# A change to a kernel

A Trainium2 kernel in Tile. Each change is traced through the code before it is run; then its result is given, and at the end why.

## The inputs

From the reference program:

~~~python
D_MODEL = 2048
BATCH = 1
SEQ = 256
DEPTH = 1
GRID_W = 64
HEAD_DIM = 128
N_HEADS = D_MODEL // HEAD_DIM
N_HEADS_NA = N_HEADS // 4
N_HEADS_DIL = N_HEADS - N_HEADS_NA
W_NA = N_HEADS_NA * HEAD_DIM
W_DIL = N_HEADS_DIL * HEAD_DIM
NA_ROWS = 8
NA_COLS = 16
NA_QCOLS = 16
NA_KCOLS = NA_QCOLS + NA_COLS
DIL_PAIRS = ((128, 1), (512, 4), (2048, 16))
D_FF = 5632
PLE_DIM = 256
ROPE_THETA = 10000.0
EPS = 1e-6
NEG = -1e30
kernel_name = "hymba_style_na_dilated_macaron_encoder"
_drawn_inputs = setup_inputs
def setup_inputs(seed: int = 0) -> dict:
    key = jax.random.key(seed)
    ks = jax.random.split(key, 24)
    D = D_MODEL
    f32 = jnp.float32
    def nrm(k, shape, scale):
        return jax.random.normal(k, shape, f32) * scale
    def gain(k):
        return 1.0 + 0.05 * jax.random.normal(k, (DEPTH, D), f32)
    return {
        "x": nrm(ks[0], (BATCH, SEQ, D), 1.0),
        "p": nrm(ks[1], (DEPTH, BATCH, SEQ, PLE_DIM), 1.0),
        "ffn1_pre_g": gain(ks[2]),
        "ffn1_w_gate": nrm(ks[3], (DEPTH, D, D_FF), D ** -0.5),
        "ffn1_w_up": nrm(ks[4], (DEPTH, D, D_FF), D ** -0.5),
        "ffn1_w_down": nrm(ks[5], (DEPTH, D_FF, D), D_FF ** -0.5),
        "ffn1_post_g": gain(ks[6]),
        "mix_pre_g": gain(ks[7]),
        "w_qkv": nrm(ks[8], (DEPTH, D, 3 * D), D ** -0.5),
        "na_rpb": nrm(ks[9], (DEPTH, N_HEADS_NA, 2 * NA_ROWS - 1, 2 * NA_COLS - 1), 0.1),
        "out_g": gain(ks[10]),
        "w_o": nrm(ks[11], (DEPTH, D, D), D ** -0.5),
        "mix_post_g": gain(ks[12]),
        "ffn2_pre_g": gain(ks[13]),
        "ffn2_w_gate": nrm(ks[14], (DEPTH, D, D_FF), D ** -0.5),
        "ffn2_w_up": nrm(ks[15], (DEPTH, D, D_FF), D ** -0.5),
        "ffn2_w_down": nrm(ks[16], (DEPTH, D_FF, D), D_FF ** -0.5),
        "ffn2_post_g": gain(ks[17]),
        "ple_pre_g": gain(ks[18]),
        "w_ple_gate": nrm(ks[19], (DEPTH, D, D), D ** -0.5),
        "w_ple_proj": nrm(ks[20], (DEPTH, PLE_DIM, D), PLE_DIM ** -0.5),
        "ple_post_g": gain(ks[21]),
    }
def setup_inputs(seed=0):
    import zlib
    import numpy as np
    out = dict(_drawn_inputs(seed))
    spreads = {}
    factors = {'ffn2_pre_g': 2.84, 'ffn2_post_g': 4.12, 'ple_pre_g': 18.896, 'ple_post_g': 3.03}
    for name, (base, spread) in spreads.items():
        noise = np.random.default_rng([zlib.crc32(name.encode()), seed]).standard_normal(out[name].shape)
        drawn = base * np.exp(spread * noise) if base else spread * noise
        out[name] = __import__('jax').numpy.asarray(drawn.astype(out[name].dtype))
    for name, factor in factors.items():
        out[name] = (out[name] * factor).astype(out[name].dtype)
    return out
~~~

## The kernel

This version passes the check below.

~~~python
from contextlib import ExitStack
import concourse.bass as bass
import concourse.tile as tile
from concourse import mybir
from concourse.masks import make_identity
from concourse._compat import with_exitstack
F32 = mybir.dt.float32
F32R = mybir.dt.float32r
AF = mybir.ActivationFunctionType
ALU = mybir.AluOpType
AX = mybir.AxisListType
PSUM = bass.MemoryType.PSUM
P = 128
D = 2048
S = 256
NT = S // P
DFF = 5632
PLE = 256
HD = 128
GW = 64
NB = 512
KB = NB // P
EPS = 1e-6
FF_GROUPS = (4, 4, 3)
SUPER = 8
MID = 3
BIG = 3.0e38
@with_exitstack
def encoder_layer(ctx: ExitStack, tc: tile.TileContext, a: dict, out: bass.AP):
    nc = tc.nc
    const = ctx.enter_context(tc.tile_pool(name="const", bufs=1))
    resid = ctx.enter_context(tc.tile_pool(name="resid", bufs=1))
    acts = ctx.enter_context(tc.tile_pool(name="acts", bufs=1))
    wpool = ctx.enter_context(tc.tile_pool(name="wpool", bufs=3))
    gpool = ctx.enter_context(tc.tile_pool(name="gpool", bufs=3))
    work = ctx.enter_context(tc.tile_pool(name="work", bufs=2))
    small = ctx.enter_context(tc.tile_pool(name="small", bufs=4))
    ps_acc = ctx.enter_context(tc.tile_pool(name="ps_acc", bufs=4, space=PSUM))
    ps_tr = ctx.enter_context(tc.tile_pool(name="ps_tr", bufs=2, space=PSUM))
    ps_o = ctx.enter_context(tc.tile_pool(name="ps_o", bufs=2, space=PSUM))
    ident = const.tile([P, P], F32, name="ident")
    make_identity(nc, ident)
    mhalf = const.tile([P, 16], F32, name="mhalf")
    nc.gpsimd.memset(mhalf, -0.5)
    def load_pairs(w, r0, nk, c0, g):
        pairs = []
        for k0 in range(0, nk, 4):
            n = min(4, nk - k0)
            raw = wpool.tile([P, 4, NB], F32, name="raw", bufs=3)
            rows_ = w[r0 + k0 * P : r0 + (k0 + n) * P, c0 : c0 + NB]
            raw_loads.append(nc.sync.dma_start(raw[:, :n], rows_.rearrange("(k p) n -> p k n", p=P)))
            for j in range(0, n, 2):
                wh = wpool.tile([P, 2, NB], F32R, name="wh", bufs=7)
                wl = wpool.tile([P, 2, NB], F32R, name="wl", bufs=7)
                if g is None:
                    nc.scalar.copy(wh, raw[:, j : j + 2])
                    nc.vector.tensor_tensor(wl, raw[:, j : j + 2], wh.bitcast(F32), op=ALU.subtract)
                else:
                    for i in range(min(2, n - j)):
                        k = r0 // P + k0 + j + i
                        nc.scalar.activation(wh[:, i], raw[:, j + i], AF.Copy, scale=g[:, k : k + 1])
                        nc.vector.scalar_tensor_tensor(
                            wl[:, i], raw[:, j + i], g[:, k : k + 1], wh[:, i].bitcast(F32),
                            op0=ALU.mult, op1=ALU.subtract,
                        )
                pairs.append((wh, wl))
        return pairs
    later, raw_loads = [], []
    def product(
        acc, lhs, w, r0, c0, g=None, first=True, last=True, steps=None, ahead=None, mid=None, jobs=True
    ):
        nk = len(lhs)
        s0 = 0
        for n in steps or [nk % SUPER] * (nk % SUPER > 0) + [SUPER] * (nk // SUPER):
            if ahead is not None:
                ahead(s0)
            pairs = load_pairs(w, r0 + s0 * P, n, c0, g)
            for t in range(NT):
                tok = slice(t * P, (t + 1) * P)
                for k in range(n):
                    if mid is not None and t == NT - 1 and s0 + n == nk and k == n - MID:
                        mid()
                    wh, wl = pairs[k // 2]
                    xh, xl = lhs[s0 + k]
                    lead = first and s0 + k == 0
                    tail = last and s0 + k == nk - 1
                    nc.tensor.matmul(acc[t], xh[:, tok], wh[:, k % 2], start=lead, stop=False)
                    nc.tensor.matmul(acc[t], xl[:, tok], wh[:, k % 2], start=False, stop=False)
                    nc.tensor.matmul(acc[t], xh[:, tok], wl[:, k % 2], start=False, stop=tail)
            s0 += n
            if jobs:
                for job in later:
                    job()
                later.clear()
    def accs(name):
        return [ps_acc.tile([P, NB], F32, name=f"{name}{t}", tag="acc") for t in range(NT)]
    def gain(g, c0, name):
        t = gpool.tile([P, NB], F32, name=name, tag="gain")
        nc.sync.dma_start(t, bass.AP(tensor=g.tensor, offset=g.offset + c0, ap=[[0, P], [1, NB]]))
        return t
    def rsqrt_mean(v, n, scale):
        m = small.tile([P, 1], F32, name="m")
        r = small.tile([P, 1], F32, name="r", bufs=30)
        c = scale * scale
        nc.vector.tensor_reduce(m, v, axis=AX.X, op=ALU.add)
        nc.gpsimd.tensor_scalar(m, m, c / n, c * EPS, op0=ALU.mult, op1=ALU.add)
        nc.gpsimd.tensor_tensor(r, m, mhalf[:, :1], op=ALU.pow)
        return r
    def squares(x, acc_col):
        sq = work.tile([P, NB], F32, name="sq", tag="sq")
        nc.scalar.activation(sq, x, AF.Square, accum_out=acc_col)
    def transposed_split(x, hi, lo, t):
        tr = ps_tr.tile([P, KB, P], F32, name="tr", tag="tr")
        for k in range(KB):
            nc.tensor.transpose(tr[:, k], x[:, k * P : (k + 1) * P], ident)
        tok = slice(t * P, (t + 1) * P)
        nc.scalar.copy(hi[:, :, tok], tr)
        nc.vector.tensor_tensor(lo[:, :, tok], tr, hi[:, :, tok].bitcast(F32), op=ALU.subtract)
    def new_split(pool, name, bufs):
        hi = pool.tile([P, KB, S], F32R, name=f"{name}_h", tag=f"{name}_h", bufs=bufs)
        lo = pool.tile([P, KB, S], F32R, name=f"{name}_l", tag=f"{name}_l", bufs=bufs)
        return hi, lo
    def rows(blocks):
        return [(hi[:, k], lo[:, k]) for hi, lo in blocks for k in range(KB)]
    h = resid.tile([P, NT, D], F32, name="h")
    row_g = const.tile([P, 5, D // P], F32, name="row_g")
    nc.sync.dma_start(row_g, a["row_gT"].rearrange("p (i k) -> p i k", i=5))
    xT = a["xT"].rearrange("(k p) s -> p k s", p=P)
    x_blocks = [new_split(acts, "u", D // NB) for _ in range(D // NB)]
    def load_x(k):
        if k % 2:
            return
        hi, lo = (u[:, k % KB : k % KB + 2] for u in x_blocks[k // KB])
        xb = work.tile([P, 2, S], F32, name="xb", tag="hg")
        nc.sync.dma_start(xb, xT[:, k : k + 2])
        nc.scalar.copy(hi, xb)
        nc.vector.tensor_tensor(lo, xb, hi.bitcast(F32), op=ALU.subtract)
    def load_h(k):
        t = k // KB - NT
        if t < 0:
            return
        with tc.issue_after(raw_loads[-1].ins):
            nc.sync.dma_start(h[:, t], a["x"][t * P : (t + 1) * P])
    def prenorm_factor(t):
        ss = small.tile([P, D // NB], F32, name="ssh")
        for b in range(D // NB):
            squares(h[:, t, b * NB : (b + 1) * NB], ss[:, b : b + 1])
        return rsqrt_mean(ss, D, 1.0)
    def residual(fg, ssf, scale, blocks, rs):
        blocks += [new_split(acts, "u", D // NB) for _ in range(D // NB)]
        r = []
        for b0 in range(0, D // NB, 2):
            for t in range(NT):
                if b0 == 0:
                    r.append(rsqrt_mean(ssf[t], D, scale))
                for b in range(b0, b0 + 2):
                    cols = slice(b * NB, (b + 1) * NB)
                    nc.vector.scalar_tensor_tensor(
                        h[:, t, cols], fg[:, t, cols], r[t], h[:, t, cols], op0=ALU.mult, op1=ALU.add
                    )
                    transposed_split(h[:, t, cols], *blocks[b], t)
                yield
        later.append(lambda: rs.extend(prenorm_factor(t) for t in range(NT)))
    def square_sums():
        return [small.tile([P, D // NB], F32, name="ssf") for _ in range(NT)]
    def swiglu(pool, f, ssf, res, blocks, rs, g_pre, w_gate, w_up, w_down, g_post):
        lhs = rows(blocks)
        f0 = 0
        for gi, ng in enumerate(FF_GROUPS):
            hid = []
            for nb in range(f0, f0 + ng):
                gate, up = accs("gate"), accs("up")
                gs = []
                def gate_out():
                    for t in range(NT):
                        s = pool.tile([P, NB], F32, name="sig")
                        nc.scalar.activation(s, gate[t], AF.Sigmoid, scale=rs[t])
                        y = pool.tile([P, NB], F32, name="gs", bufs=3)
                        nc.vector.scalar_tensor_tensor(
                            y, gate[t], rs[t], s, op0=ALU.mult, op1=ALU.mult
                        )
                        gs.append(y)
                if rs is None:
                    steps = [1, 1] + [2] * 7
                    product(gate, lhs, w_gate, 0, nb * NB, g=g_pre, steps=steps, ahead=load_x)
                    product(up, lhs, w_up, 0, nb * NB, g=g_pre, steps=[4] * 4, ahead=load_h)
                    rs = [prenorm_factor(t) for t in range(NT)]
                    gate_out()
                else:
                    product(gate, lhs, w_gate, 0, nb * NB, g=g_pre)
                    gate_out()
                    product(up, lhs, w_up, 0, nb * NB, g=g_pre)
                split = new_split(pool, "hid", 4)
                for t in range(NT):
                    y = pool.tile([P, NB], F32, name="hm")
                    nc.vector.scalar_tensor_tensor(y, up[t], rs[t], gs[t], op0=ALU.mult, op1=ALU.mult)
                    later.append(lambda y=y, split=split, t=t: transposed_split(y, *split, t))
                hid.append(split)
            last = gi == len(FF_GROUPS) - 1
            hrows = rows(hid)
            for b in range(D // NB):
                gp = gain(g_post, b * NB, "g_post") if last else None
                acc = accs("down")
                def down_out(t):
                    f_t = f[:, t, b * NB : (b + 1) * NB]
                    if gi == 0:
                        nc.scalar.copy(f_t, acc[t])
                    else:
                        nc.vector.tensor_tensor(f_t, f_t, acc[t], op=ALU.add)
                    if last:
                        squares(f_t, ssf[t][:, b : b + 1])
                        nc.vector.tensor_tensor(f_t, f_t, gp, op=ALU.mult)
                def mid():
                    down_out(0)
                    if last and b == D // NB - 1:
                        next(res)
                product(acc, hrows, w_down, f0 * NB, b * NB, mid=mid)
                down_out(1)
            f0 += ng
    with tc.tile_pool(name="ffn1", bufs=2) as pool:
        f = pool.tile([P, NT, D], F32, name="f", bufs=1)
        ssf, u_blocks, u_rs = square_sums(), [], []
        res = residual(f, ssf, 2.0, u_blocks, u_rs)
        swiglu(
            pool, f, ssf, res, x_blocks, None, row_g[:, 0],
            a["ffn1_w_gate"], a["ffn1_w_up"], a["ffn1_w_down"], a["ffn1_post_g"],
        )
        list(res)
    rs = u_rs
    mix = ctx.enter_context(ExitStack())
    pool = mix.enter_context(tc.tile_pool(name="mix", bufs=1))
    with ExitStack() as att:
        mconst = att.enter_context(tc.tile_pool(name="mconst", bufs=1))
        attn = att.enter_context(tc.tile_pool(name="attn", bufs=1))
        dil_bias = mconst.tile([P, NT, S], F32, name="dil_bias")
        nc.sync.dma_start(dil_bias, a["dil_bias"].rearrange("(t p) k -> p t k", p=P))
        na_mask = attn.tile([P, NT, S], F32, name="na_mask", tag="y", bufs=2)
        nc.sync.dma_start(na_mask, a["na_mask"].rearrange("(t p) k -> p t k", p=P))
        na_bias = [
            pool.tile([P, KB, S], F32, name="na_bias", tag=f"hid_{x}", bufs=4) for x in "hl"
        ]
        for t in range(NT):
            nc.sync.dma_start(na_bias[t], a["na_bias"][t * P : (t + 1) * P].rearrange("p (h k) -> p h k", h=KB))
            mask = na_mask[:, t].unsqueeze(1).broadcast_to([P, KB, S])
            nc.vector.tensor_tensor(na_bias[t], na_bias[t], mask, op=ALU.add)
        rope = mconst.tile([P, NT, 2, HD], F32, name="rope")
        nc.sync.dma_start(rope, a["rope"].rearrange("(t p) c d -> p t c d", p=P))
        lhs = rows(u_blocks)
        rq = []
        def query_factor():
            for t in range(NT):
                r = small.tile([P, 1], F32, name="rq", bufs=2)
                nc.vector.tensor_scalar(r, rs[t], HD**-0.5, 0.0, op0=ALU.mult, op1=ALU.add)
                rq.append(r)
        later.append(query_factor)
        def heads_transposed(acc, fac, rotate, name):
            hi, lo = (attn.tile([P, KB, S], F32R, name=f"{name}_{x}") for x in "hl")
            def turn(y, t):
                tr = ps_tr.tile([P, KB, P], F32, name="tr", tag="tr")
                for k in range(KB):
                    nc.tensor.transpose(tr[:, k], y[:, k].rearrange("p a d -> p (a d)"), ident)
                tok = slice(t * P, (t + 1) * P)
                nc.scalar.copy(hi[:, :, tok], tr)
                nc.vector.tensor_tensor(lo[:, :, tok], tr, hi[:, :, tok].bitcast(F32), op=ALU.subtract)
            for t in range(NT):
                y = attn.tile([P, KB, 2, HD // 2], F32, name="y", tag="y", bufs=2)
                src = acc[t].rearrange("p (h a d) -> p h a d", a=2, d=HD // 2)
                if rotate:
                    z = work.tile([P, KB, 2, HD // 2], F32, name="z", tag="sq")
                    cos = rope[:, t, 0].unsqueeze(1).broadcast_to([P, KB, HD])
                    nsin = rope[:, t, 1, : HD // 2].unsqueeze(1).broadcast_to([P, KB, HD // 2])
                    sin = rope[:, t, 1, HD // 2 :].unsqueeze(1).broadcast_to([P, KB, HD // 2])
                    nc.vector.scalar_tensor_tensor(
                        y.rearrange("p h a d -> p h (a d)"), acc[t].rearrange("p (h d) -> p h d", d=HD),
                        fac[t], cos, op0=ALU.mult, op1=ALU.mult,
                    )
                    nc.vector.scalar_tensor_tensor(
                        z[:, :, 0], src[:, :, 1], fac[t], nsin, op0=ALU.mult, op1=ALU.mult
                    )
                    nc.vector.scalar_tensor_tensor(
                        z[:, :, 1], src[:, :, 0], fac[t], sin, op0=ALU.mult, op1=ALU.mult
                    )
                    nc.vector.tensor_tensor(y, y, z, op=ALU.add)
                else:
                    nc.scalar.activation(y, src, AF.Copy, scale=fac[t])
                later.append(lambda y=y, t=t: turn(y, t))
            return hi, lo
        def attend(qT, kT, v, bias, o_split):
            for t in range(NT):
                tok = slice(t * P, (t + 1) * P)
                o = ps_o.tile([P, KB, HD], F32, name="o")
                den = small.tile([P, KB], F32, name="den")
                for h0 in range(0, KB, 2):
                    sc = ps_tr.tile([P, 2, S], F32, name="sc", tag="tr")
                    pr = attn.tile([P, 2, S], F32, name="pr", bufs=2)
                    for j in range(2):
                        hh = h0 + j
                        for i, (x, y) in enumerate(((0, 0), (1, 0), (0, 1))):
                            nc.tensor.matmul(
                                sc[:, j], qT[x][:, hh, tok], kT[y][:, hh], start=i == 0, stop=i == 2
                            )
                    for j in range(2):
                        hh = h0 + j
                        sb = attn.tile([P, S], F32, name="sb", bufs=2)
                        nmax = small.tile([P, 1], F32, name="nmax")
                        nc.vector.tensor_tensor_reduce(
                            sb, sc[:, j], bias(t, hh), -1.0, BIG,
                            op0=ALU.add, op1=ALU.min, accum_out=nmax,
                        )
                        nc.scalar.activation(
                            pr[:, j], sb, AF.Exp, bias=nmax, scale=-1.0, accum_out=den[:, hh : hh + 1]
                        )
                    pt = ps_tr.tile([P, 2, NT, P], F32, name="pt", tag="tr")
                    for j in range(2):
                        for kt in range(NT):
                            nc.tensor.transpose(pt[:, j, kt], pr[:, j, kt * P : (kt + 1) * P], ident)
                    pts = attn.tile([P, 2, NT, P], F32, name="pts", bufs=2)
                    nc.scalar.copy(pts, pt)
                    for j in range(2):
                        hh = h0 + j
                        for kt in range(NT):
                            nc.tensor.matmul(
                                o[:, hh], pts[:, j, kt], v[:, kt, hh * HD : (hh + 1) * HD],
                                start=kt == 0, stop=kt == NT - 1,
                            )
                sq = work.tile([P, KB, HD], F32, name="sq", tag="sq")
                nc.scalar.activation(sq, o, AF.Square)
                ss = small.tile([P, KB], F32, name="sso")
                nc.vector.tensor_reduce(ss, sq, axis=AX.X, op=ALU.add)
                d2 = small.tile([P, KB], F32, name="d2")
                nc.vector.scalar_tensor_tensor(d2, den, HD * EPS, den, op0=ALU.mult, op1=ALU.mult)
                nc.vector.tensor_tensor(ss, ss, d2, op=ALU.add)
                nc.vector.tensor_scalar(ss, ss, 1.0 / HD, 0.0, op0=ALU.mult, op1=ALU.add)
                ro = small.tile([P, KB], F32, name="ro")
                nc.gpsimd.tensor_tensor(ro, ss, mhalf[:, :KB], op=ALU.pow)
                on = work.tile([P, KB, HD], F32, name="on", tag="hg")
                nc.vector.tensor_tensor(
                    on, o, ro.unsqueeze(2).broadcast_to([P, KB, HD]), op=ALU.mult
                )
                on = on.rearrange("p h d -> p (h d)")
                later.append(lambda on=on, t=t: transposed_split(on, *o_split, t))
        w_na, w_dil = 4 * HD, 12 * HD
        o_blocks = []
        for g in range(4):
            if g == 0:
                c = (0, w_na, 2 * w_na)
            else:
                c = tuple(3 * w_na + i * w_dil + (g - 1) * NB for i in range(3))
            acc = accs("q")
            product(acc, lhs, a["w_qkv"], 0, c[0], g=row_g[:, 1])
            qT = heads_transposed(acc, rq, g > 0, "qT")
            acc = accs("k")
            product(acc, lhs, a["w_qkv"], 0, c[1], g=row_g[:, 1])
            kT = heads_transposed(acc, rs, g > 0, "kT")
            acc = accs("v")
            product(acc, lhs, a["w_qkv"], 0, c[2], g=row_g[:, 1])
            v = attn.tile([P, NT, NB], F32, name="v")
            for t in range(NT):
                nc.scalar.activation(v[:, t], acc[t], AF.Copy, scale=rs[t])
            o_split = new_split(pool, "hid", 4)
            if g == 0:
                bias = lambda t, hh: na_bias[t][:, hh]
            else:
                bias = lambda t, hh: dil_bias[:, t]
            attend(qT, kT, v, bias, o_split)
            o_blocks.append(o_split)
    lhs = rows(o_blocks)
    pool2 = mix.enter_context(tc.tile_pool(name="mix_f", bufs=1))
    f = pool2.tile([P, NT, D], F32, name="f")
    ssf, u_blocks, rs = square_sums(), [], []
    res = residual(f, ssf, 1.0, u_blocks, rs)
    early = 12
    def mix_out(b, acc, t, gp):
        squares(acc[t], ssf[t][:, b : b + 1])
        nc.vector.tensor_tensor(f[:, t, b * NB : (b + 1) * NB], acc[t], gp, op=ALU.mult)
    started = []
    for b in range(2):
        acc = accs("mo")
        product(acc, lhs[:early], a["w_o"], 0, b * NB, g=row_g[:, 4], last=False, jobs=b > 0)
        started.append(acc)
    for b in range(D // NB):
        gp = gain(a["mix_post_g"], b * NB, "g_post")
        acc = started[b] if b < 2 else accs("mo")
        def mid():
            mix_out(b, acc, 0, gp)
            if b == D // NB - 1:
                next(res)
        k0 = early if b < 2 else 0
        product(acc, lhs[k0:], a["w_o"], k0 * P, b * NB, g=row_g[:, 4], first=k0 == 0, mid=mid)
        mix_out(b, acc, 1, gp)
    list(res)
    mix.close()
    ffn2 = ctx.enter_context(ExitStack())
    f_pool = ffn2.enter_context(tc.tile_pool(name="f2", bufs=1, side="right"))
    p_h = work.tile([P, PLE // P, S], F32R, name="p_h", tag="hg")
    p_l = work.tile([P, PLE // P, S], F32R, name="p_l", tag="hg")
    with tc.tile_pool(name="ffn2", bufs=2) as pool:
        pT = pool.tile([P, PLE // P, S], F32, name="pT", tag="hm")
        nc.sync.dma_start(pT, a["pT"].rearrange("(k p) s -> p k s", p=P))
        nc.scalar.copy(p_h, pT)
        nc.vector.tensor_tensor(p_l, pT, p_h.bitcast(F32), op=ALU.subtract)
        f = f_pool.tile([P, NT, D], F32, name="f")
        ssf, ple_blocks, ple_rs = square_sums(), [], []
        res = residual(f, ssf, 2.0, ple_blocks, ple_rs)
        swiglu(
            pool, f, ssf, res, u_blocks, rs, row_g[:, 2],
            a["ffn2_w_gate"], a["ffn2_w_up"], a["ffn2_w_down"], a["ffn2_post_g"],
        )
    pool = ctx.enter_context(tc.tile_pool(name="ple", bufs=1))
    p_rows = [(p_h[:, k], p_l[:, k]) for k in range(PLE // P)]
    pp = []
    for b in range(D // NB):
        acc = accs("pp")
        product(acc, p_rows, a["w_ple_proj"], 0, b * NB)
        for t in range(NT):
            y = pool.tile([P, NB], F32, name="pp", bufs=NT * D // NB)
            nc.scalar.copy(y, acc[t])
            pp.append(y)
    list(res)
    ffn2.close()
    rs = ple_rs
    lhs = rows(ple_blocks)
    z = pool.tile([P, NT, D], F32, name="z")
    ssz = square_sums()
    for b in range(D // NB):
        cols = slice(b * NB, (b + 1) * NB)
        gp = gain(a["ple_post_g"], b * NB, "g_post")
        acc = accs("pg")
        product(acc, lhs, a["w_ple_gate"], 0, b * NB, g=row_g[:, 3])
        for t in range(NT):
            s = pool.tile([P, NB], F32, name="sig", bufs=2)
            nc.scalar.activation(s, acc[t], AF.Sigmoid, scale=rs[t])
            nc.vector.tensor_tensor(s, s, pp[b * NT + t], op=ALU.mult)
            squares(s, ssz[t][:, b : b + 1])
            nc.vector.tensor_tensor(z[:, t, cols], s, gp, op=ALU.mult)
    for t in range(NT):
        r = rsqrt_mean(ssz[t], D, 1.0)
        for b in range(D // NB):
            cols = slice(b * NB, (b + 1) * NB)
            nc.vector.scalar_tensor_tensor(
                z[:, t, cols], z[:, t, cols], r, h[:, t, cols], op0=ALU.mult, op1=ALU.add
            )
            nc.sync.dma_start(out[t * P : (t + 1) * P, cols], z[:, t, cols])
def _shape_constants():
    import numpy as np
    inv = np.float32(10000.0) ** (-np.arange(0, HD, 2, dtype=np.float32) / np.float32(HD))
    ang = np.arange(S, dtype=np.float32)[:, None] * inv.astype(np.float32)[None, :]
    cos, sin = np.cos(ang).astype(np.float32), np.sin(ang).astype(np.float32)
    rope = np.stack([cos, cos, -sin, sin], axis=1).reshape(S, 2, HD)
    i, j = np.arange(S)[:, None], np.arange(S)[None, :]
    count = np.zeros((S, S), np.int64)
    for window, dil in ((128, 1), (512, 4), (2048, 16)):
        reach = window // (2 * dil)
        count += ((i - j) % dil == 0) & (np.abs(i // dil - j // dil) <= reach)
    dil_bias = np.where(count > 0, np.log(np.maximum(count, 1)), -1e30).astype(np.float32)
    qc, kc = np.arange(S)[:, None] % GW, np.arange(S)[None, :] % GW
    q0 = np.clip(qc - 8, 0, GW - 16)
    na_mask = np.where((kc >= q0) & (kc < q0 + 16), 0.0, -1e30).astype(np.float32)
    return {"rope": rope, "dil_bias": dil_bias, "na_mask": na_mask}
def _bias_rows(rpb):
    import numpy as np
    i, j = np.arange(S)[:, None], np.arange(S)[None, :]
    dr = j // GW - i // GW + 7
    dc = np.clip(j % GW - i % GW + 15, 0, 30)
    return rpb[:, dr, dc].transpose(1, 0, 2).reshape(S, -1)
_WEIGHTS = [
    "ffn1_w_gate", "ffn1_w_up", "ffn1_w_down", "w_qkv", "w_o",
    "ffn2_w_gate", "ffn2_w_up", "ffn2_w_down", "w_ple_gate", "w_ple_proj",
]
_ROW_GAINS = ["ffn1_pre_g", "mix_pre_g", "ffn2_pre_g", "ple_pre_g", "out_g"]
_GAINS = ["ffn1_post_g", "mix_post_g", "ffn2_post_g", "ple_post_g"]
def kernel(**inputs):
    import numpy as np
    import concourse.bacc as bacc
    from concourse.bass_utils import run_bass_kernel_spmd
    x = np.asarray(inputs["x"])[0]
    arrays = {
        "x": x,
        "xT": x.T,
        "pT": np.asarray(inputs["p"])[0, 0].T,
        "row_gT": np.concatenate(
            [np.asarray(inputs[n])[0].reshape(D // P, P).T for n in _ROW_GAINS], axis=1
        ),
        "na_bias": _bias_rows(np.asarray(inputs["na_rpb"])[0]),
    }
    for name in _WEIGHTS + _GAINS:
        arrays[name] = np.asarray(inputs[name])[0]
    arrays.update(_shape_constants())
    arrays = {k: np.ascontiguousarray(v) for k, v in arrays.items()}
    nc = bacc.Bacc("TRN2", target_bir_lowering=False, num_devices=1, dynamic_dma_scratch_size=2048)
    aps = {
        k: nc.dram_tensor(f"in_{k}", v.shape, mybir.dt.from_np(v.dtype), kind="ExternalInput").ap()
        for k, v in arrays.items()
    }
    out = nc.dram_tensor("out", (S, D), F32, kind="ExternalOutput").ap()
    with tile.TileContext(nc) as tc:
        encoder_layer(tc, aps, out)
    r = run_bass_kernel_spmd(nc, [{f"in_{k}": v for k, v in arrays.items()}], core_ids=[0])
    return r.results[0]["out"].reshape(1, S, D)
~~~

## The check

Each version is built for the chip and then run in the instruction-level simulator with its race detector on. The run must end, and the outputs must be finite and agree with the reference within bounds. A version can fail by a data race, a semaphore race, a deadlock, NaN or inf, wrong values, a read of memory that it has not written, or a refusal by the build. The simulator fills memory that was never written with NaN and refuses most reads of bytes that still belong to an earlier tile. Tile gives a tile its slot at its first write; tiles of one tag take their slots in the order in which the code first writes them, while other ready work may be reordered; a deadlock over slots is found when the kernel is built.

## Change 1, to the kernel above

~~~diff
--- before.py
+++ after.py
@@ -21,7 +21,7 @@
 NB = 512
 KB = NB // P
 EPS = 1e-6
-FF_GROUPS = (4, 4, 3)
+FF_GROUPS = (3, 3, 3, 2)
 SUPER = 8
 MID = 3
 BIG = 3.0e38
@@ -32,66 +32,122 @@
     resid = ctx.enter_context(tc.tile_pool(name="resid", bufs=1))
     acts = ctx.enter_context(tc.tile_pool(name="acts", bufs=1))
     wpool = ctx.enter_context(tc.tile_pool(name="wpool", bufs=3))
-    gpool = ctx.enter_context(tc.tile_pool(name="gpool", bufs=3))
+    gpool = ctx.enter_context(tc.tile_pool(name="gpool", bufs=1))
     work = ctx.enter_context(tc.tile_pool(name="work", bufs=2))
     small = ctx.enter_context(tc.tile_pool(name="small", bufs=4))
-    ps_acc = ctx.enter_context(tc.tile_pool(name="ps_acc", bufs=4, space=PSUM))
+    ps_acc = ctx.enter_context(tc.tile_pool(name="ps_acc", bufs=6, space=PSUM))
     ps_tr = ctx.enter_context(tc.tile_pool(name="ps_tr", bufs=2, space=PSUM))
-    ps_o = ctx.enter_context(tc.tile_pool(name="ps_o", bufs=2, space=PSUM))
     ident = const.tile([P, P], F32, name="ident")
     make_identity(nc, ident)
     mhalf = const.tile([P, 16], F32, name="mhalf")
     nc.gpsimd.memset(mhalf, -0.5)
-    def load_pairs(w, r0, nk, c0, g):
-        pairs = []
+    def load_rows(w, r0, n, c0):
+        raw = wpool.tile([P, 4, NB], F32, name="raw", bufs=4)
+        rows_ = w[r0 : r0 + n * P, c0 : c0 + NB]
+        raw_loads.append(nc.sync.dma_start(raw[:, :n], rows_.rearrange("(k p) n -> p k n", p=P)))
+        return raw
+    def split(raw):
+        n = raw.shape[1]
+        wh = wpool.tile([P, 2, NB], F32R, name="wh", bufs=6)
+        wl = wpool.tile([P, 2, NB], F32R, name="wl", bufs=6)
+        nc.scalar.copy(wh[:, :n], raw)
+        nc.vector.tensor_tensor(wl[:, :n], raw, wh[:, :n].bitcast(F32), op=ALU.subtract)
+        return [(wh[:, i], wl[:, i]) for i in range(n)]
+    def load_parts(w, r0, nk, c0):
+        parts = []
         for k0 in range(0, nk, 4):
             n = min(4, nk - k0)
-            raw = wpool.tile([P, 4, NB], F32, name="raw", bufs=3)
-            rows_ = w[r0 + k0 * P : r0 + (k0 + n) * P, c0 : c0 + NB]
-            raw_loads.append(nc.sync.dma_start(raw[:, :n], rows_.rearrange("(k p) n -> p k n", p=P)))
+            raw = load_rows(w, r0 + k0 * P, n, c0)
             for j in range(0, n, 2):
-                wh = wpool.tile([P, 2, NB], F32R, name="wh", bufs=7)
-                wl = wpool.tile([P, 2, NB], F32R, name="wl", bufs=7)
-                if g is None:
-                    nc.scalar.copy(wh, raw[:, j : j + 2])
-                    nc.vector.tensor_tensor(wl, raw[:, j : j + 2], wh.bitcast(F32), op=ALU.subtract)
-                else:
-                    for i in range(min(2, n - j)):
-                        k = r0 // P + k0 + j + i
-                        nc.scalar.activation(wh[:, i], raw[:, j + i], AF.Copy, scale=g[:, k : k + 1])
-                        nc.vector.scalar_tensor_tensor(
-                            wl[:, i], raw[:, j + i], g[:, k : k + 1], wh[:, i].bitcast(F32),
-                            op0=ALU.mult, op1=ALU.subtract,
-                        )
-                pairs.append((wh, wl))
-        return pairs
-    later, raw_loads = [], []
+                parts += split(raw[:, j : min(j + 2, n)])
+        return parts
+    def mac(acc, xs, parts, first=False, last=False):
+        for i, ((xh, xl), (wh, wl)) in enumerate(zip(xs, parts)):
+            lead, tail = first and i == 0, last and i == len(parts) - 1
+            nc.tensor.matmul(acc, xh, wh, start=lead, stop=False)
+            nc.tensor.matmul(acc, xl, wh, start=False, stop=False)
+            nc.tensor.matmul(acc, xh, wl, start=False, stop=tail)
+    def of_tile(lhs, t):
+        tok = slice(t * P, (t + 1) * P)
+        return [(hi[:, tok], lo[:, tok]) for hi, lo in lhs]
+    later, raw_loads, ffn_pool = [], [], [None]
     def product(
-        acc, lhs, w, r0, c0, g=None, first=True, last=True, steps=None, ahead=None, mid=None, jobs=True
+        acc, lhs, w, r0, c0, first=True, last=True, steps=None, ahead=None, mid=None, jobs=True
     ):
         nk = len(lhs)
         s0 = 0
         for n in steps or [nk % SUPER] * (nk % SUPER > 0) + [SUPER] * (nk // SUPER):
             if ahead is not None:
                 ahead(s0)
-            pairs = load_pairs(w, r0 + s0 * P, n, c0, g)
+            parts = load_parts(w, r0 + s0 * P, n, c0)
             for t in range(NT):
-                tok = slice(t * P, (t + 1) * P)
-                for k in range(n):
-                    if mid is not None and t == NT - 1 and s0 + n == nk and k == n - MID:
-                        mid()
-                    wh, wl = pairs[k // 2]
-                    xh, xl = lhs[s0 + k]
-                    lead = first and s0 + k == 0
-                    tail = last and s0 + k == nk - 1
-                    nc.tensor.matmul(acc[t], xh[:, tok], wh[:, k % 2], start=lead, stop=False)
-                    nc.tensor.matmul(acc[t], xl[:, tok], wh[:, k % 2], start=False, stop=False)
-                    nc.tensor.matmul(acc[t], xh[:, tok], wl[:, k % 2], start=False, stop=tail)
+                xs = of_tile(lhs[s0 : s0 + n], t)
+                lead, tail = first and s0 == 0, last and s0 + n == nk
+                cut = n - MID if mid is not None and t == NT - 1 and s0 + n == nk else 0
+                if cut > 0:
+                    mac(acc[t], xs[:cut], parts[:cut], first=lead)
+                    lead = False
+                if mid is not None and t == NT - 1 and s0 + n == nk:
+                    mid()
+                cut = max(cut, 0)
+                mac(acc[t], xs[cut:], parts[cut:], first=lead, last=tail)
             s0 += n
             if jobs:
-                for job in later:
-                    job()
-                later.clear()
+                run_later()
+    def run_later():
+        for job in later:
+            job()
+        later.clear()
+    def pair_product(lhs, sums, wa, ca, wb, cb):
+        a11, a12 = of_tile(lhs[:2], 0), of_tile(lhs[2:4], 0)
+        a22 = of_tile(lhs[2:4], 1)
+        s1, s2, s3, s4 = sums
+        nk = len(lhs)
+        def bank(x):
+            return ps_acc.tile([P, NB], F32, name=f"pair_{x}", tag="acc")
+        def part(name):
+            return ffn_pool[0].tile([P, NB], F32, name=name, tag="part", bufs=5)
+        def add(out_, x, y):
+            nc.vector.tensor_tensor(out_, x, y, op=ALU.add)
+        def rest(w, k, c, accs_, first=None, last=False):
+            parts = load_parts(w, k * P, 4, c)
+            for t, acc in accs_:
+                mac(acc, of_tile(lhs[k : k + 4], t), parts, first=first is acc, last=last)
+        ra, rb = load_rows(wa, 0, 4, ca), load_rows(wb, 0, 4, cb)
+        x = bank("x")
+        mac(x, a11, split(ra[:, :2]), first=True, last=True)
+        p1 = part("p1")
+        nc.scalar.copy(p1, x)
+        add(ra[:, :2], ra[:, :2], rb[:, :2])
+        z = bank("z")
+        mac(z, s1, split(ra[:, :2]), first=True, last=True)
+        r5 = part("r5")
+        nc.scalar.copy(r5, z)
+        v = bank("v")
+        rest(wb, 4, cb, [(1, v), (0, z)], first=v)
+        run_later()
+        add(ra[:, :2], ra[:, :2], rb[:, 2:])
+        mac(x, s2, split(ra[:, :2]), last=True)
+        w_ = part("w")
+        nc.scalar.copy(w_, x)
+        mac(z, s4, split(rb[:, 2:]))
+        add(rb[:, 2:], rb[:, :2], rb[:, 2:])
+        rest(wb, 8, cb, [(1, v), (0, z)])
+        mac(x, s3, split(rb[:, 2:]), last=True)
+        nc.vector.tensor_tensor(r5, r5, x, op=ALU.subtract)
+        y = bank("y")
+        mac(y, a12, split(ra[:, 2:]), first=True)
+        add(ra[:, :2], ra[:, :2], ra[:, 2:])
+        rest(wa, 4, ca, [(0, y), (1, x)])
+        mac(x, a22, split(ra[:, :2]))
+        rest(wb, 12, cb, [(1, v), (0, z)], last=True)
+        nc.vector.tensor_tensor(r5, r5, v, op=ALU.add)
+        nc.vector.tensor_tensor(w_, z, w_, op=ALU.subtract)
+        rest(wa, 8, ca, [(0, y), (1, x)])
+        rest(wa, 12, ca, [(0, y), (1, x)], last=True)
+        assert nk == 16
+        nc.vector.tensor_tensor(p1, y, p1, op=ALU.add)
+        return (p1, x), (w_, r5)
     def accs(name):
         return [ps_acc.tile([P, NB], F32, name=f"{name}{t}", tag="acc") for t in range(NT)]
     def gain(g, c0, name):
@@ -109,13 +165,33 @@
     def squares(x, acc_col):
         sq = work.tile([P, NB], F32, name="sq", tag="sq")
         nc.scalar.activation(sq, x, AF.Square, accum_out=acc_col)
-    def transposed_split(x, hi, lo, t):
+    def transposed_split(x, hi, lo, t, g=None, tag="hg"):
         tr = ps_tr.tile([P, KB, P], F32, name="tr", tag="tr")
         for k in range(KB):
             nc.tensor.transpose(tr[:, k], x[:, k * P : (k + 1) * P], ident)
         tok = slice(t * P, (t + 1) * P)
+        if g is not None:
+            y = work.tile([P, KB, P], F32, name="y_g", tag=tag)
+            nc.vector.tensor_tensor(y, tr, g.unsqueeze(2).broadcast_to([P, KB, P]), op=ALU.mult)
+            tr = y
         nc.scalar.copy(hi[:, :, tok], tr)
         nc.vector.tensor_tensor(lo[:, :, tok], tr, hi[:, :, tok].bitcast(F32), op=ALU.subtract)
+        return tr
+    def token_sums(a11, a12, a21, a22):
+        hi, lo = (
+            acts.tile([P, 2, 2, 2, P], F32R, name=f"sums_{x}", tag=f"sums_{x}") for x in "hl"
+        )
+        y = [work.tile([P, 2, 2, P], F32, name="y_s", tag="hg") for _ in range(2)]
+        nc.vector.tensor_tensor(y[0][:, 0], a21, a22, op=ALU.subtract)
+        nc.vector.tensor_tensor(y[0][:, 1], y[0][:, 0], a11, op=ALU.subtract)
+        nc.vector.tensor_tensor(y[1][:, 0], a11, a21, op=ALU.subtract)
+        nc.vector.tensor_tensor(y[1][:, 1], a12, y[0][:, 1], op=ALU.add)
+        for i in range(2):
+            nc.scalar.copy(hi[:, i], y[i])
+            nc.vector.tensor_tensor(lo[:, i], y[i], hi[:, i].bitcast(F32), op=ALU.subtract)
+        return [
+            [(hi[:, i, j, k], lo[:, i, j, k]) for k in range(2)] for i in range(2) for j in range(2)
+        ]
     def new_split(pool, name, bufs):
         hi = pool.tile([P, KB, S], F32R, name=f"{name}_h", tag=f"{name}_h", bufs=bufs)
         lo = pool.tile([P, KB, S], F32R, name=f"{name}_l", tag=f"{name}_l", bufs=bufs)
@@ -127,14 +203,20 @@
     nc.sync.dma_start(row_g, a["row_gT"].rearrange("p (i k) -> p i k", i=5))
     xT = a["xT"].rearrange("(k p) s -> p k s", p=P)
     x_blocks = [new_split(acts, "u", D // NB) for _ in range(D // NB)]
+    x_first = []
     def load_x(k):
         if k % 2:
             return
         hi, lo = (u[:, k % KB : k % KB + 2] for u in x_blocks[k // KB])
         xb = work.tile([P, 2, S], F32, name="xb", tag="hg")
         nc.sync.dma_start(xb, xT[:, k : k + 2])
-        nc.scalar.copy(hi, xb)
-        nc.vector.tensor_tensor(lo, xb, hi.bitcast(F32), op=ALU.subtract)
+        xg = work.tile([P, 2, S], F32, name="xg", tag="y0" if k < KB else "sq")
+        g = row_g[:, 0, k : k + 2]
+        nc.vector.tensor_tensor(xg, xb, g.unsqueeze(2).broadcast_to([P, 2, S]), op=ALU.mult)
+        nc.scalar.copy(hi, xg)
+        nc.vector.tensor_tensor(lo, xg, hi.bitcast(F32), op=ALU.subtract)
+        if k < KB:
+            x_first.append(xg)
     def load_h(k):
         t = k // KB - NT
         if t < 0:
@@ -146,9 +228,9 @@
         for b in range(D // NB):
             squares(h[:, t, b * NB : (b + 1) * NB], ss[:, b : b + 1])
         return rsqrt_mean(ss, D, 1.0)
-    def residual(fg, ssf, scale, blocks, rs):
+    def residual(fg, ssf, scale, blocks, rs, g, sums=None):
         blocks += [new_split(acts, "u", D // NB) for _ in range(D // NB)]
-        r = []
+        r, y0 = [], []
         for b0 in range(0, D // NB, 2):
             for t in range(NT):
                 if b0 == 0:
@@ -158,44 +240,56 @@
                     nc.vector.scalar_tensor_tensor(
                         h[:, t, cols], fg[:, t, cols], r[t], h[:, t, cols], op0=ALU.mult, op1=ALU.add
                     )
-                    transposed_split(h[:, t, cols], *blocks[b], t)
+                    y = transposed_split(
+                        h[:, t, cols], *blocks[b], t, g[:, b * KB : (b + 1) * KB],
+                        tag="y0" if b == 0 else "hg",
+                    )
+                    if b == 0:
+                        y0.append(y)
                 yield
+        if sums is not None:
+            later.append(lambda: sums.extend(token_sums(*(y[:, i : i + 2] for y in y0 for i in (0, 2)))))
         later.append(lambda: rs.extend(prenorm_factor(t) for t in range(NT)))
     def square_sums():
         return [small.tile([P, D // NB], F32, name="ssf") for _ in range(NT)]
-    def swiglu(pool, f, ssf, res, blocks, rs, g_pre, w_gate, w_up, w_down, g_post):
+    def swiglu(pool, f, ssf, res, blocks, rs, sums, w_gate, w_up, w_down, g_post):
         lhs = rows(blocks)
+        ffn_pool[0] = pool
         f0 = 0
+        def gated(x, t):
+            s = pool.tile([P, NB], F32, name="sig", bufs=1)
+            nc.scalar.activation(s, x, AF.Sigmoid, scale=rs[t])
+            y = pool.tile([P, NB], F32, name="gs", bufs=3)
+            nc.vector.scalar_tensor_tensor(y, x, rs[t], s, op0=ALU.mult, op1=ALU.mult)
+            return y
         for gi, ng in enumerate(FF_GROUPS):
             hid = []
             for nb in range(f0, f0 + ng):
-                gate, up = accs("gate"), accs("up")
-                gs = []
-                def gate_out():
-                    for t in range(NT):
-                        s = pool.tile([P, NB], F32, name="sig")
-                        nc.scalar.activation(s, gate[t], AF.Sigmoid, scale=rs[t])
-                        y = pool.tile([P, NB], F32, name="gs", bufs=3)
-                        nc.vector.scalar_tensor_tensor(
-                            y, gate[t], rs[t], s, op0=ALU.mult, op1=ALU.mult
-                        )
-                        gs.append(y)
-                if rs is None:
-                    steps = [1, 1] + [2] * 7
-                    product(gate, lhs, w_gate, 0, nb * NB, g=g_pre, steps=steps, ahead=load_x)
-                    product(up, lhs, w_up, 0, nb * NB, g=g_pre, steps=[4] * 4, ahead=load_h)
-                    rs = [prenorm_factor(t) for t in range(NT)]
-                    gate_out()
+                c0 = nb * NB
+                if nb > 0:
+                    gate, up = pair_product(lhs, sums, w_gate, c0, w_up, c0)
+                    gs = [gated(gate[t], t) for t in range(NT)]
                 else:
-                    product(gate, lhs, w_gate, 0, nb * NB, g=g_pre)
-                    gate_out()
-                    product(up, lhs, w_up, 0, nb * NB, g=g_pre)
-                split = new_split(pool, "hid", 4)
+                    gate, up = accs("gate"), accs("up")
+                    if rs is None:
+                        steps = [1, 1] + [2] * 7
+                        product(gate, lhs, w_gate, 0, c0, steps=steps, ahead=load_x)
+                        a1, a2 = x_first
+                        half = [slice(t * P, (t + 1) * P) for t in range(NT)]
+                        sums += token_sums(*(x[:, :, h_] for h_ in half for x in (a1, a2)))
+                        product(up, lhs, w_up, 0, c0, steps=[4] * 4, ahead=load_h)
+                        rs = [prenorm_factor(t) for t in range(NT)]
+                        gs = [gated(gate[t], t) for t in range(NT)]
+                    else:
+                        product(gate, lhs, w_gate, 0, c0)
+                        gs = [gated(gate[t], t) for t in range(NT)]
+                        product(up, lhs, w_up, 0, c0)
+                split_ = new_split(pool, "hid", 3)
                 for t in range(NT):
                     y = pool.tile([P, NB], F32, name="hm")
                     nc.vector.scalar_tensor_tensor(y, up[t], rs[t], gs[t], op0=ALU.mult, op1=ALU.mult)
-                    later.append(lambda y=y, split=split, t=t: transposed_split(y, *split, t))
-                hid.append(split)
+                    later.append(lambda y=y, s_=split_, t=t: transposed_split(y, *s_, t))
+                hid.append(split_)
             last = gi == len(FF_GROUPS) - 1
             hrows = rows(hid)
             for b in range(D // NB):
@@ -220,9 +314,9 @@
     with tc.tile_pool(name="ffn1", bufs=2) as pool:
         f = pool.tile([P, NT, D], F32, name="f", bufs=1)
         ssf, u_blocks, u_rs = square_sums(), [], []
-        res = residual(f, ssf, 2.0, u_blocks, u_rs)
+        res = residual(f, ssf, 2.0, u_blocks, u_rs, row_g[:, 1])
         swiglu(
-            pool, f, ssf, res, x_blocks, None, row_g[:, 0],
+            pool, f, ssf, res, x_blocks, None, [],
             a["ffn1_w_gate"], a["ffn1_w_up"], a["ffn1_w_down"], a["ffn1_post_g"],
         )
         list(res)
@@ -285,10 +379,10 @@
                     nc.scalar.activation(y, src, AF.Copy, scale=fac[t])
                 later.append(lambda y=y, t=t: turn(y, t))
             return hi, lo
-        def attend(qT, kT, v, bias, o_split):
+        def attend(qT, kT, v, bias, o_split, g):
             for t in range(NT):
                 tok = slice(t * P, (t + 1) * P)
-                o = ps_o.tile([P, KB, HD], F32, name="o")
+                o = ps_acc.tile([P, KB, HD], F32, name="o", tag="acc")
                 den = small.tile([P, KB], F32, name="den")
                 for h0 in range(0, KB, 2):
                     sc = ps_tr.tile([P, 2, S], F32, name="sc", tag="tr")
@@ -338,7 +432,7 @@
                     on, o, ro.unsqueeze(2).broadcast_to([P, KB, HD]), op=ALU.mult
                 )
                 on = on.rearrange("p h d -> p (h d)")
-                later.append(lambda on=on, t=t: transposed_split(on, *o_split, t))
+                later.append(lambda on=on, t=t: transposed_split(on, *o_split, t, g))
         w_na, w_dil = 4 * HD, 12 * HD
         o_blocks = []
         for g in range(4):
@@ -347,13 +441,13 @@
             else:
                 c = tuple(3 * w_na + i * w_dil + (g - 1) * NB for i in range(3))
             acc = accs("q")
-            product(acc, lhs, a["w_qkv"], 0, c[0], g=row_g[:, 1])
+            product(acc, lhs, a["w_qkv"], 0, c[0])
             qT = heads_transposed(acc, rq, g > 0, "qT")
             acc = accs("k")
-            product(acc, lhs, a["w_qkv"], 0, c[1], g=row_g[:, 1])
+            product(acc, lhs, a["w_qkv"], 0, c[1])
             kT = heads_transposed(acc, rs, g > 0, "kT")
             acc = accs("v")
-            product(acc, lhs, a["w_qkv"], 0, c[2], g=row_g[:, 1])
+            product(acc, lhs, a["w_qkv"], 0, c[2])
             v = attn.tile([P, NT, NB], F32, name="v")
             for t in range(NT):
                 nc.scalar.activation(v[:, t], acc[t], AF.Copy, scale=rs[t])
@@ -362,13 +456,13 @@
                 bias = lambda t, hh: na_bias[t][:, hh]
             else:
                 bias = lambda t, hh: dil_bias[:, t]
-            attend(qT, kT, v, bias, o_split)
+            attend(qT, kT, v, bias, o_split, row_g[:, 4, g * KB : (g + 1) * KB])
             o_blocks.append(o_split)
     lhs = rows(o_blocks)
     pool2 = mix.enter_context(tc.tile_pool(name="mix_f", bufs=1))
     f = pool2.tile([P, NT, D], F32, name="f")
-    ssf, u_blocks, rs = square_sums(), [], []
-    res = residual(f, ssf, 1.0, u_blocks, rs)
+    ssf, u_blocks, u_sums, rs = square_sums(), [], [], []
+    res = residual(f, ssf, 1.0, u_blocks, rs, row_g[:, 2], u_sums)
     early = 12
     def mix_out(b, acc, t, gp):
         squares(acc[t], ssf[t][:, b : b + 1])
@@ -376,7 +470,7 @@
     started = []
     for b in range(2):
         acc = accs("mo")
-        product(acc, lhs[:early], a["w_o"], 0, b * NB, g=row_g[:, 4], last=False, jobs=b > 0)
+        product(acc, lhs[:early], a["w_o"], 0, b * NB, last=False, jobs=b > 0)
         started.append(acc)
     for b in range(D // NB):
         gp = gain(a["mix_post_g"], b * NB, "g_post")
@@ -386,7 +480,7 @@
             if b == D // NB - 1:
                 next(res)
         k0 = early if b < 2 else 0
-        product(acc, lhs[k0:], a["w_o"], k0 * P, b * NB, g=row_g[:, 4], first=k0 == 0, mid=mid)
+        product(acc, lhs[k0:], a["w_o"], k0 * P, b * NB, first=k0 == 0, mid=mid)
         mix_out(b, acc, 1, gp)
     list(res)
     mix.close()
@@ -401,9 +495,9 @@
         nc.vector.tensor_tensor(p_l, pT, p_h.bitcast(F32), op=ALU.subtract)
         f = f_pool.tile([P, NT, D], F32, name="f")
         ssf, ple_blocks, ple_rs = square_sums(), [], []
-        res = residual(f, ssf, 2.0, ple_blocks, ple_rs)
+        res = residual(f, ssf, 2.0, ple_blocks, ple_rs, row_g[:, 3])
         swiglu(
-            pool, f, ssf, res, u_blocks, rs, row_g[:, 2],
+            pool, f, ssf, res, u_blocks, rs, u_sums,
             a["ffn2_w_gate"], a["ffn2_w_up"], a["ffn2_w_down"], a["ffn2_post_g"],
         )
     pool = ctx.enter_context(tc.tile_pool(name="ple", bufs=1))
@@ -426,7 +520,7 @@
         cols = slice(b * NB, (b + 1) * NB)
         gp = gain(a["ple_post_g"], b * NB, "g_post")
         acc = accs("pg")
-        product(acc, lhs, a["w_ple_gate"], 0, b * NB, g=row_g[:, 3])
+        product(acc, lhs, a["w_ple_gate"], 0, b * NB)
         for t in range(NT):
             s = pool.tile([P, NB], F32, name="sig", bufs=2)
             nc.scalar.activation(s, acc[t], AF.Sigmoid, scale=rs[t])
@@ -487,7 +581,7 @@
         arrays[name] = np.asarray(inputs[name])[0]
     arrays.update(_shape_constants())
     arrays = {k: np.ascontiguousarray(v) for k, v in arrays.items()}
-    nc = bacc.Bacc("TRN2", target_bir_lowering=False, num_devices=1, dynamic_dma_scratch_size=2048)
+    nc = bacc.Bacc("TRN2", target_bir_lowering=False, num_devices=1, dynamic_dma_scratch_size=512)
     aps = {
         k: nc.dram_tensor(f"in_{k}", v.shape, mybir.dt.from_np(v.dtype), kind="ExternalInput").ap()
         for k, v in arrays.items()
~~~

### Trace

**1. Hunks in order.**
- `FF_GROUPS` becomes `(3, 3, 3, 2)`.
- Pools: `gpool` bufs 1, `ps_acc` bufs 6, `ps_o` gone. `raw` has 4 slots, `wh`/`wl` 6 each.
- `load_pairs` becomes `load_rows`, `split`, `load_parts`, `mac`, `of_tile`. `product` is rebuilt on them and the row gains leave the weights.
- `pair_product`: seven half-products over k tiles 0-3, banks x, z, v, y, tag `part` with 5 slots.
- `transposed_split` takes `g` and writes `y_g` (tag `hg` or `y0`). `token_sums` writes `y_s` (tag `hg`, two tiles) and `sums_h`/`sums_l`.
- `load_x` adds `xg`. `residual` may queue `token_sums` in `later`. `swiglu` uses `pair_product` for nb > 0, with `hid` bufs 3.
- `attend` takes `o` from tag `acc`. Gain arguments leave the callers. DMA scratch falls from 2048 to 512.

**2. Algebra of `pair_product`.** Let b11 and b21 be the halves of `ra`, b12 and b22 those of `rb`. `token_sums` gives s1=a21-a22, s2=s1-a11, s3=a11-a21, s4=a12+s2.
- x = a11b11 + s2(b11+b12+b22) + s3(b12+b22) = a21b11 - a22(b11+b12+b22). Adding a22(b11+b12+b22+b21) gives a21b11 + a22b21, gate for token tile 1.
- `r5` = s1(b11+b12) - x (before the a22 term) + v, which is a21b12 + a22b22 plus the remainder, up for tile 1.
- `w_` = z - (P1+P6) = a11b12 + a12b22 plus the remainder, up for tile 0.
- `p1` + y is gate for tile 0.

The remainders at k=4, 8, 12 go to v and x for t=1, z and y for t=0. The returned order `(p1, x), (w_, r5)` matches. The values are right.

**3. PSUM flags and banks.** Does x keep its sum when `mac(x, s2, ...)` follows a matmul with stop=True? The Trainium skill's PSUM page says the last flag behaves as 0x0 and that the written bits stay until the next first matmul in the bank. Each of x, z, v, y has its own bank, so no other start clears its bits. Both `first=first is acc` and the default None give the right lead. ScalarE copies x and z between matmuls, and Tile orders such same-bank accesses. Six `acc` banks and two `tr` banks make 8. Flags and banks hold.

**4. Operands.** `tensor_tensor(y, tr, g broadcast)` has one PSUM input and one SBUF input on VectorE, and writes fp32 to SBUF. `tensor_tensor(w_, z, w_)` likewise has one PSUM input. `mac` slices are [P,128] by [P,512]. `split` on n=1 writes and reads only `wh[:, :1]`. All are legal.

**5. SBUF space in the attention phase.**
- h 16, acts 32+8, wpool 32+24+24, gpool 2, work 12: 150 KiB = 153600 B.
- const is 512+64+320 = 896 B. small has 64 buffers of 32 B = 2048 B.
- mix 32, mconst 4, attn 34 (y 4, qT 8, kT 8, v 4, pr 4, sb 2, pts 4): 70 KiB = 71680 B.
- The total is 228224 B. The active 229376 B less 512 leaves about 228,700 B, so about 500 B remain if the scratch argument counts bytes per partition.

The ffn phases need 62 KiB in place of 70. Space fits on the printed numbers.

**6. `hg` in the earlier phases.** In ffn1, `xb` tiles die after VectorE multiplies them, so the two `y_s` get slots. In attention, `on` for t=0 and t=1 fill both slots. `y_g` for t=0 then needs `on` t=0 released. That tile's only readers are its four transposes, which write `tr` before `y_g` is written. No circle forms.

**7. `hg` in ffn2.** Who holds the two slots? `p_h = work.tile(..., tag="hg")` and `p_l` are untouched by the diff, and `work` has bufs=2. They are written before `swiglu` and last read in `product(acc, p_rows, ...)`, after all of ffn2. The mix residual only queues `later.append(lambda: sums.extend(token_sums(...)))`, and nothing runs `later` between `list(res)` and the writes of `p_h` and `p_l`. The job runs after the first step of ffn2's nb=0 gate product. There `y = [work.tile(..., name="y_s", tag="hg") ...]` is third and fourth in line behind `p_h` and `p_l`.

**8. Can the release come anyway, since other ready work may be reordered?** The pp matmuls need no ffn2 data, but they need `acc` banks and `wh`/`wl` slots.
- At nb=1, `mac(z, s1, ...)` is the first write of bank z and needs `sums_h` and `sums_l`, hence `y_s`.
- pp's `acc` tiles are later tiles of tag `acc`, so their first write cannot pass that of z.
- The circle is: `y_s` waits for `p_h`; `p_h` waits for the pp matmuls; these wait for their turn in `acc`; that waits for z; z waits for s1; s1 waits for `y_s`.

No schedule opens it. The old code had no other `hg` user in ffn2, which is why holding both slots did no harm there.

**9. Residual at ffn2's end.** `y_g` for b=1 also asks for `hg` while `p_h` and `p_l` live. Here the pp products do not need that result, so this one alone would clear once pp has run.

**10. The group of two.** For nb 9 and 10 the down product has nk=8, so the steps are `[8]`. nb=9's transposes run inside nb=10's `pair_product`. nb=10's two jobs stay in `later` until `run_later()` after that only step. At b=0 the matmuls therefore read rows 4-7 of `hrows`, the `hid` tile of nb=10, before any line writes it. With groups of three the steps are [4, 8], and the jobs run before block 2 is read. This is a second certain fault, in both ffn1 and ffn2: a read of unwritten bytes. How the builder treats such a read is not shown.

**11. Other slots.** `part` takes three tiles per pair out of five. `gs` takes two of three. `hid` with 3 slots serves groups of at most three. `raw` is altered in place after its earlier `split` reads, an ordinary write-after-read. `gain` with one slot only serialises. `o` in tag `acc` needs one bank at a time beside the drained q, k, v banks. These hold.

**12. Weighing.** Two faults are certain: the slot circle on `hg` (steps 7, 8) and the unwritten `hid` tile (step 10). The first is found when the kernel is built. The second would show as NaN or a refused read only in a run, unless the builder rejects it while building. The forecast is a deadlock over slots, with the unwritten read as the nearest alternative.

Verdict before the run: it deadlocks (chance of passing: 2 in 100).

### Result

The version deadlocked.

~~~text
DeadlockException: Deadlock detected!
Tile g_post_13641 (needed by I-13642, InstDMACopy from kernel.py::155) is waiting for a slot of tag 'gain' of pool 'gpool' (bufs=1); all of that tag's slots are held by g_post_13547.
Tile y_s_8779 (needed by I-8781, InstTensorTensor from kernel.py::185) is waiting for a slot of tag 'hg' of pool 'work' (bufs=2); all of that tag's slots are held by p_h_8693, p_l_8694.
Tile raw_9240 (needed by I-9241, InstDMACopy from kernel.py::47) is waiting for a slot of tag 'raw' (without tag= or offset=, a tile's tag is its name) of pool 'wpool' (bufs=4); all of that tag's slots are held by raw_9035, raw_9037, raw_9139, raw_9196.
Tile wh_9145 (needed by I-9147, InstTensorCopy from kernel.py::53) is waiting for a slot of tag 'wh' (without tag= or offset=, a tile's tag is its name) of pool 'wpool' (bufs=6); all of that tag's slots are held by wh_9054, wh_9069, wh_9073, wh_9116, wh_9128, wh_9141.
If the tiles on a line above must be live at the same time, raise bufs= for their tag or give some of them another tag.
  line 590, in kernel: with tile.TileContext(nc) as tc:
~~~

## Trying a fix

Steps 7 and 8 found it: y_s_8779 waits for tag hg, both slots held by p_h_8693 and p_l_8694. They need slots outside hg; f_pool outlives the pp products. Step 10's unwritten hid read is mended too: the down product's first step must cover only KB rows.

~~~diff
--- before.py
+++ after.py
@@ -309,5 +309,5 @@
                     if last and b == D // NB - 1:
                         next(res)
-                product(acc, hrows, w_down, f0 * NB, b * NB, mid=mid)
+                product(acc, hrows, w_down, f0 * NB, b * NB, steps=[KB, len(hrows) - KB], mid=mid)
                 down_out(1)
             f0 += ng
@@ -487,6 +487,6 @@
     ffn2 = ctx.enter_context(ExitStack())
     f_pool = ffn2.enter_context(tc.tile_pool(name="f2", bufs=1, side="right"))
-    p_h = work.tile([P, PLE // P, S], F32R, name="p_h", tag="hg")
-    p_l = work.tile([P, PLE // P, S], F32R, name="p_l", tag="hg")
+    p_h = f_pool.tile([P, PLE // P, S], F32R, name="p_h")
+    p_l = f_pool.tile([P, PLE // P, S], F32R, name="p_l")
     with tc.tile_pool(name="ffn2", bufs=2) as pool:
         pT = pool.tile([P, PLE // P, S], F32, name="pT", tag="hm")
~~~

With p_h and p_l in f_pool, y_s has both hg slots. The 4 KiB more bring ffn2 to 224128 B of about 228,700 B. Groups of three keep steps [4, 8]; the group of two gets [4, 4], so nb=10's transposes precede the reads of rows 4-7. The pool closes after the last pp read. The remaining risk is a fault hidden behind the deadlock, such as bounds in the half-products; passing is likely. Chance of passing: 83 in 100.

The patched version stopped with an error in the simulator.

~~~text
RuntimeError: I-554: start=False matmul into pair_z_518 outside an open accumulation group in that PSUM bank (none started, already stopped, or the data belongs to another group): missing start=True?
~~~

### A second try, on top of the first

The first try's build went through: the deadlock is gone, and a fault it hid shows. I-554 is a start=False matmul into pair_z_518, outside any open group. In pair_product, mac(z, s1, ..., first=True, last=True) stops z's group; r5 is copied; then rest(wb, 4, ...) starts only v (first=v) and adds to z. Step 3 cleared this by the chip's written bits, but this check wants an open group. The change's new pair_product set it off, and x repeats it after p1, w_ and the s3 product. This repair starts a group after each stop and carries the earlier sums in SBUF: P1+P6 in w_, that plus P7 in a fourth part tile u, and P5 moved into w_ before r5 changes. This avoids reading an open group.

~~~diff
--- before.py
+++ after.py
@@ -110,8 +110,8 @@
         def add(out_, x, y):
             nc.vector.tensor_tensor(out_, x, y, op=ALU.add)
-        def rest(w, k, c, accs_, first=None, last=False):
+        def rest(w, k, c, accs_, first=False, last=False):
             parts = load_parts(w, k * P, 4, c)
             for t, acc in accs_:
-                mac(acc, of_tile(lhs[k : k + 4], t), parts, first=first is acc, last=last)
+                mac(acc, of_tile(lhs[k : k + 4], t), parts, first=first, last=last)
         ra, rb = load_rows(wa, 0, 4, ca), load_rows(wb, 0, 4, cb)
         x = bank("x")
@@ -125,28 +125,32 @@
         nc.scalar.copy(r5, z)
         v = bank("v")
-        rest(wb, 4, cb, [(1, v), (0, z)], first=v)
+        rest(wb, 4, cb, [(1, v), (0, z)], first=True)
         run_later()
         add(ra[:, :2], ra[:, :2], rb[:, 2:])
-        mac(x, s2, split(ra[:, :2]), last=True)
+        mac(x, s2, split(ra[:, :2]), first=True, last=True)
         w_ = part("w")
-        nc.scalar.copy(w_, x)
+        add(w_, p1, x)
         mac(z, s4, split(rb[:, 2:]))
         add(rb[:, 2:], rb[:, :2], rb[:, 2:])
         rest(wb, 8, cb, [(1, v), (0, z)])
-        mac(x, s3, split(rb[:, 2:]), last=True)
-        nc.vector.tensor_tensor(r5, r5, x, op=ALU.subtract)
+        mac(x, s3, split(rb[:, 2:]), first=True, last=True)
+        u = part("u")
+        add(u, w_, x)
+        nc.vector.tensor_tensor(w_, r5, w_, op=ALU.subtract)
+        nc.vector.tensor_tensor(r5, r5, u, op=ALU.subtract)
         y = bank("y")
         mac(y, a12, split(ra[:, 2:]), first=True)
         add(ra[:, :2], ra[:, :2], ra[:, 2:])
+        mac(x, a22, split(ra[:, :2]), first=True)
         rest(wa, 4, ca, [(0, y), (1, x)])
-        mac(x, a22, split(ra[:, :2]))
         rest(wb, 12, cb, [(1, v), (0, z)], last=True)
         nc.vector.tensor_tensor(r5, r5, v, op=ALU.add)
-        nc.vector.tensor_tensor(w_, z, w_, op=ALU.subtract)
+        add(w_, z, w_)
         rest(wa, 8, ca, [(0, y), (1, x)])
         rest(wa, 12, ca, [(0, y), (1, x)], last=True)
         assert nk == 16
         nc.vector.tensor_tensor(p1, y, p1, op=ALU.add)
-        return (p1, x), (w_, r5)
+        add(u, u, x)
+        return (p1, u), (w_, r5)
     def accs(name):
         return [ps_acc.tile([P, NB], F32, name=f"{name}{t}", tag="acc") for t in range(NT)]
~~~

Every group in x, y, z and v now begins with start=True and is read only after its stop. The sums stay exact: gate tile 1 is u + x, up tile 0 is z + P5 - P1 - P6, up tile 1 is P5 - u + v. Four part tiles per pair fit the five slots, and SBUF does not grow. What remains is a fault later in the run, which the simulator has not reached; passing is likely. Chance of passing: 85 in 100.

The patched version passed the check.

The pass bears out both patches together for the check; the patched version was not run on a chip. They cure the deadlock and the refused accumulation. The `steps=[KB, len(hrows) - KB]` hunk was not tested alone, so step 10's fault is not proven by a run. Given up are 4 KiB in ffn2, a fourth `part` tile per pair, and the continued sums in banks x and z.

## Why change 1 failed

The rule that decides the deadlock is printed with the check: slots of one tag go in the order of first writes, and a circle over slots is found when the kernel is built. Before the change, tiles that lived through ffn2 could fill a tag because nothing else in ffn2 asked for it.

The second fault follows a rule that the simulator's message gives for matmuls written like this one: with start=False such a matmul needs an open accumulation group in its bank, and a stop closes that group. Before the change each `acc` tile had one start and one stop, also where `w_o` was taken in two parts, and was read after the stop. The Trainium skill's PSUM page has the last flag leave the written bits set, so this refusal belongs to the check. By that page the chip would have kept adding.

On a chip. The build stops while the instructions are being ordered, so no program exists and nothing reaches a chip.

The trace in hindsight. The forecast of a deadlock was right. Step 7 decided it by naming the holders and the two `y_s` tiles behind them, and step 8 closed the circle through `acc`.

Step 3 is wrong for the check. It asked whether x keeps its sum after a stop and answered from the written bits alone, but the simulator also follows open groups and refused the same pattern in z. Step 12 therefore counted two faults where a third stood in the code.

Recounted, 228224 B against about 228,700 B in step 5 and the algebra of step 2 hold. The patched version computes the same four sums with its groups restarted, and it passed.

Step 10's reading of the steps `[8]` also holds by the code. No run showed that fault by itself: the first stopped while ordering, and the second already had the new steps. Step 9's claim that its wait would clear was not run.

To carry over. When a change adds a tile under an existing tag, list which tiles of that tag are live at that point and whether their last reader can run before the new tile's consumers. When jobs are deferred into step loops, recheck for each new group size that they run before their output is read. For every matmul with start=False, check that its group is still open in that bank; after a stop, the simulator refused such a matmul here, and where the next matmul there starts a group instead, the start overwrites, so the sum so far must then be kept elsewhere.
